# A change to a kernel

A Trainium2 kernel in Tile for eight cores. Each change is traced through the code before it is run; then its result is given, and at the end why.

## The inputs

From the reference program:

~~~python
D_MODEL = 2048
BATCH = 1
SEQ = 256
DEPTH = 1
CHUNK = 64
N_META = 16
LEFT_PAD = CHUNK - N_META
Q_BLOCK = 128
MLA_HEADS = 16
Q_LORA = 512
KV_LORA = 512
QK_NOPE = 128
QK_ROPE = 64
V_HEAD = 128
MLA_WIDTH = MLA_HEADS * V_HEAD
MLA_SCALE = (QK_NOPE + QK_ROPE) ** -0.5
RET_HEADS = 8
RET_DK = 256
RET_DV = 256
RET_WIDTH = RET_HEADS * RET_DV
ROPE_BASE = 10000.0
IN_SIZES = (Q_LORA, KV_LORA, QK_ROPE, RET_HEADS * RET_DK, RET_HEADS * RET_DK, RET_WIDTH, RET_WIDTH, D_MODEL, D_MODEL)
IN_WIDTH = sum(IN_SIZES)
N_GROUPS = 4
EXPERTS_PER_GROUP = 8
N_EXPERTS = N_GROUPS * EXPERTS_PER_GROUP
TOP_K = 2
D_FF_EXPERT = 512
MOE_BLOCK = 128
ALPHA = (2.0 * DEPTH) ** 0.25
BETA = (8.0 * DEPTH) ** -0.25
LN_EPS = 1e-5
kernel_name = 'hybrid_mla_retention_hmoe_deepnorm'
_drawn_inputs = setup_float32
def setup_float32(seed: int = 0) -> dict:
    key = jax.random.key(0)
    ks = jax.random.split(key, 24)
    f32 = jnp.float32
    def nrm(k, shape, scale):
        return jax.random.normal(k, shape, f32) * scale
    return {
        'x': nrm(ks[0], (BATCH, SEQ, D_MODEL), 1.0),
        'meta': nrm(ks[1], (N_META, D_MODEL), 1.0),
        'ln_in_g': 1.0 + nrm(ks[2], (D_MODEL,), 0.02),
        'ln_in_b': nrm(ks[3], (D_MODEL,), 0.02),
        'w_in': nrm(ks[4], (DEPTH, D_MODEL, IN_WIDTH), D_MODEL ** -0.5),
        'w_uq': nrm(ks[5], (DEPTH, Q_LORA, MLA_HEADS * (QK_NOPE + QK_ROPE)), Q_LORA ** -0.5),
        'w_ukv': nrm(ks[6], (DEPTH, KV_LORA, MLA_HEADS * (QK_NOPE + V_HEAD)), KV_LORA ** -0.5),
        'cq_g': 1.0 + nrm(ks[7], (DEPTH, Q_LORA), 0.02),
        'ckv_g': 1.0 + nrm(ks[8], (DEPTH, KV_LORA), 0.02),
        'ret_gn_g': 1.0 + nrm(ks[9], (DEPTH, RET_WIDTH), 0.02),
        'w_pa': nrm(ks[10], (DEPTH, MLA_WIDTH, D_MODEL), BETA * MLA_WIDTH ** -0.5),
        'w_pb': nrm(ks[11], (DEPTH, RET_WIDTH, D_MODEL), BETA * RET_WIDTH ** -0.5),
        'w_out': nrm(ks[12], (DEPTH, D_MODEL, D_MODEL), BETA * D_MODEL ** -0.5),
        'ln1_g': 1.0 + nrm(ks[13], (DEPTH, D_MODEL), 0.02),
        'ln1_b': nrm(ks[14], (DEPTH, D_MODEL), 0.02),
        'w_group': nrm(ks[15], (DEPTH, D_MODEL, N_GROUPS), D_MODEL ** -0.5),
        'b_group': nrm(ks[16], (DEPTH, N_GROUPS), 0.01),
        'w_expert': nrm(ks[17], (DEPTH, D_MODEL, N_EXPERTS), D_MODEL ** -0.5),
        'b_expert': nrm(ks[18], (DEPTH, N_EXPERTS), 0.01),
        'w1': nrm(ks[19], (DEPTH, N_EXPERTS, D_MODEL, D_FF_EXPERT), D_MODEL ** -0.5),
        'w3': nrm(ks[20], (DEPTH, N_EXPERTS, D_MODEL, D_FF_EXPERT), D_MODEL ** -0.5),
        'w2': nrm(ks[21], (DEPTH, N_EXPERTS, D_FF_EXPERT, D_MODEL), BETA * D_FF_EXPERT ** -0.5),
        'ln2_g': 1.0 + nrm(ks[22], (DEPTH, D_MODEL), 0.02),
        'ln2_b': nrm(ks[23], (DEPTH, D_MODEL), 0.02),
    }
def setup_float32(seed=0):
    import zlib
    import numpy as np
    out = dict(_drawn_inputs(seed))
    spreads = {}
    factors = {'w_uq': 2.671,
     'cq_g': 8.0,
     'ckv_g': 8.0,
     'ret_gn_g': 32.166,
     'b_expert': 16.603,
     'ln2_g': 22.495,
     'ln2_b': 22.981,
     'b_group': 40.806}
    for name, (base, spread) in spreads.items():
        noise = np.random.default_rng([zlib.crc32(name.encode()), seed]).standard_normal(out[name].shape)
        drawn = base * np.exp(spread * noise) if base else spread * noise
        out[name] = __import__('jax').numpy.asarray(drawn.astype(out[name].dtype))
    for name, factor in factors.items():
        out[name] = (out[name] * factor).astype(out[name].dtype)
    return out
def setup_inputs():
    return {k: jnp.asarray(v).astype(jnp.bfloat16) for k, v in setup_float32(0).items()}
~~~

## The kernel

This version passes the check below. Parts that the changes do not touch are left out, as marked.

~~~python
import numpy as np
import ml_dtypes
import concourse.bass as bass
import concourse.tile as tile
from concourse import mybir
from concourse.kernels.custom_comms.mesh import (
    tile_mesh_allgather_device,
    tile_mesh_alltoall_device,
)
F32 = mybir.dt.float32
BF16 = mybir.dt.bfloat16
H16 = mybir.dt.float16
U32 = mybir.dt.uint32
ALU = mybir.AluOpType
ACT = mybir.ActivationFunctionType
AX = mybir.AxisListType
NC = 8
GROUPS = [list(range(NC))]
D = 2048
KT = 16
NX = 256
NM = 16
NT = NX + NM
EPS = 1e-5
ALPHA = 2.0 ** 0.25
MLA_SCALE = 192.0 ** -0.5
CAP = 64
ROUND = CAP
ARENA = 36 * 1024 + 512 + 20 * 8192
DEPTH_Q = 4
PAYF = NT // 2 + 4
O_RQ = 1088
O_RK = O_RQ + 2048
O_RV = O_RK + 2048
O_RG = O_RV + 2048
O_GA = O_RG + 2048
O_GB = O_GA + 2048
def input_shard_spec():
    ax = ("core_a", "core_b", "hbm")
    return {
# ... lines 41 to 47 left out
        "w1": (None, ax, None, None),
        "w3": (None, ax, None, None),
        "w2": (None, ax, None, None),
    }
def _positions():
    pos = np.zeros(NT)
    pos[:NX] = NM + np.arange(NX)
    pos[NX:] = np.arange(NM)
    return pos
def _rope(dim):
    inv = 10000.0 ** (-np.arange(0, dim, 2, dtype=np.float64) / dim)
    ang = inv[:, None] * _positions()[None, :]
    return np.cos(ang), np.sin(ang)
def _consts():
# ... lines 62 to 67 left out
    e["blk"][:] = (q[:, None] == q[None, :]) / D
    e["ident"] = np.ascontiguousarray(np.eye(128).astype(np.float16)).view(np.float32)
    selk = np.zeros((24, 6, 128))
    for i in range(6):
        for p in range(128):
            selk[i * 4 + p % 4, i, p] = 1
    selk = selk.reshape(24, -1)
    cb, sb = _rope(256)
    rt = {"cosb": cb, "sinb": sb}
    ca, sa = _rope(64)
    rt["cosa"] = np.concatenate([ca] * 4, 0)
    rt["sina"] = np.concatenate([-sa, -sa, sa, sa], 0)
    ind = np.zeros((2, 128))
    ind[0, :64] = 1
# ... lines 82 to 85 left out
    for t in range(2):
        for j in range(2):
            mneg[j, t, :] = np.where(tok_chunk > 2 * t + j, -1e30, 0.0)
    bf["mneg"] = mneg.reshape(2, -1)
    pa = np.zeros((128, 128))
    pb = np.zeros((128, 128))
    for blk in range(4):
        for i in range(32):
            pa[(blk // 2) * 32 + i, blk * 32 + i] = 1
            pb[(1 - blk // 2) * 32 + i, blk * 32 + i] = 1
    hf["perma"], hf["permb"] = pa, pb
    hf["upper"] = np.triu(np.ones((128, 128)), 1) - 4096.0 * np.eye(128)
    band = np.zeros((128, 135))
    for p in range(128):
        band[p, 7 + 8 * (p % 16)] = 1
    hf["band"] = band
    f["iota"] = np.broadcast_to(np.where(np.arange(CAP) < ROUND, np.arange(CAP) - 4096.0, 1e6), (128, CAP))
    f["io32"] = np.broadcast_to(np.arange(32), (128, 32))
    f["grp32"] = np.broadcast_to(np.arange(32) // 8, (128, 32))
    hm = np.zeros((128, 2))
    for p in range(128):
        hm[p, (p // 32) % 2] = 1
    f["hmask"] = hm
    dec = np.zeros((8, 128, 2, NX))
    n = np.arange(NX)
    for h in range(8):
        g = 1.0 - 2.0 ** (-5.0 - h)
        d = n[None, :] - np.arange(128)[:, None]
        dec[h, :, 0, :] = np.where(d >= 0, g ** np.maximum(d, 0), 0.0) / 16.0
        dec[h, :NM, 1, :] = g ** (16 + n[None, :] - np.arange(NM)[:, None]) / 16.0
    return bf, hf, f, e, selk, dec.astype(np.float32), rt
def _pack(parts, dt):
    offs, cols, o = {}, [], 0
    for k, v in parts.items():
        offs[k] = (o, v.shape[1])
        cols.append(v)
        o += v.shape[1]
    return offs, np.ascontiguousarray(np.concatenate(cols, 1).astype(dt))
PLACED = {
    "selk": (0, 6.3, 1536), "lnr": (0, 6.3, 1024), "cfl": (0, 9, 520), "rt": (0, 5, 2176), "dec": (0, 3, 1024), "decm": (0, 3, 1024), "wr": (0, 8, 1280), "cb": (0, 5, 1344), "ch": (0, 17, 1038), "est": (0, 17, 768),
    "wre": (0, 3, 1024), "wrg": (0, 3, 128), "ones": (0, 9, 256),
    "lnv0": (0, 1, 1024), "lnv1": (0, 1, 1024), "lnv2": (6.3, 8, 1024), "lnv3": (6.3, 8, 1024), "lnv4": (6.3, 17, 1024), "lnv5": (6.3, 17, 1024),
    "xo": (0, 0, 1024), "xm": (0, 0, 1024), "l0h": (0, 0, 1024), "lmh": (0, 0, 1024), "l0hr": (0, 1, 1024), "lmhr": (0, 3, 512),
    "l0t1": (0, 1, 2048), "lmt1": (0, 0, 2048), "l1t1": (8, 9, 2048), "l2t1": (17, 17, 2048), "sqj": (0, 17, 1024),
    "hall": (0, 6, 8192), "payf": (1, 2, 560), "csq": (1, 1, 1088), "callf": (0, 4, 4480), "h0": (1, 8, 2048),
    "sd": (3, 3, 1536), "kvt": (4, 6, 3072), "qn": (4, 5, 1024), "qrh": (4, 5, 1024), "kn": (5, 5, 1088), "krw": (2, 2, 544), "kro": (2, 5, 544),
    "rot_rq": (2, 3, 1024), "rot_rk": (2, 3, 1088), "rvT": (2, 3, 1088), "rv": (2, 3, 1536), "gT": (3, 4, 2048), "wrp": (3, 4, 2048), "oT": (3, 6, 2048),
    "qr": (4, 5, 512), "prb0": (5, 6, 1088), "prb1": (5, 6, 1088), "gate_ga": (5, 6.6, 1024), "gate_gb": (6, 6.3, 1024), "m_pb": (6.3, 7, 2048), "m_pa": (6.6, 7, 2048),
    "pT0": (6, 6, 1536), "pT1": (6, 6, 1536), "mT": (6.6, 7, 1024), "oall1": (3, 6.3, 8192), "oall0": (4, 6.6, 8192),
    "part": (7, 8, 8192), "recv": (6, 8, 8192), "l1r": (8, 8, 2048), "h1b": (8, 9, 1024), "h1all": (7, 16, 8192), "hr": (8, 8, 1024), "h1": (8, 17, 2048),
    "P": (9, 9, 1024), "PW": (9, 9, 1024), "xT": (9, 14, 8192), "PWT": (9, 16, 1024), "Y": (12, 16, 8192), "part2": (9, 17, 8192), "recv2": (14, 17, 8192),
    "P2": (14.5, 14.5, 1024), "PW2": (14.5, 14.5, 1024), "PWT2": (14.5, 14.5, 1024), "xT2": (14.5, 14.5, 8192), "Y2": (14.5, 14.5, 8192),
    "x1_0": (14.5, 14.5, 8192), "x1_1": (14.5, 14.5, 8192), "x3_0": (14.5, 14.5, 8192), "x3_1": (14.5, 14.5, 8192),
    "x2_0_0": (14.5, 14.5, 8192), "x2_0_1": (14.5, 14.5, 8192), "x2_1_0": (14.5, 14.5, 8192), "x2_1_1": (14.5, 14.5, 8192),
    "l2r": (17, 17, 2048), "yo": (17, 17, 1024), "yall0": (16, 17, 4096), "yall1": (16, 17, 4096),
    "w_c": (0, 2.1, 8192), "w_rq": (0, 2, 8192), "w_rk": (0, 2.1, 8192), "w_rv": (0, 2.2, 8192), "w_rg": (0, 3, 8192), "w_lat": (0, 4, 8192), "w_ga": (0, 5, 8192), "w_gb": (0, 6, 8192),
    "w_pb": (0, 6.3, 8192), "w_pa": (0, 6.6, 8192), "w_o": (0, 7, 8192),
}
FIRST_EXPERT_STAGE = 2.2
STAGES = [0, 1, 2, 2.1, 2.2, 3, 4, 5, 6, 6.3, 6.6, 7, 8, 9, 10, 11, 12, 13, 14, 14.5, 15, 16, 17]
class Plan:
    def __init__(self, size):
        self.size, self.placed, self.base = size, {}, 0
    def find(self, n, p0, p1):
        busy = sorted((o, o + m) for o, m, q0, q1 in self.placed.values() if q0 <= p1 and p0 <= q1 and o + m > self.base)
        at = self.base
        for lo, hi in busy:
            if lo - at >= n:
                break
            at = max(at, hi)
        return at if at + n <= self.size else None
    def add(self, name, n, p0, p1):
        n = -(-n // 32) * 32
        at = self.find(n, p0, p1)
        assert at is not None, f"no room for {name}"
        self.placed[name] = (at, n, p0, p1)
    def close_small(self):
        self.base = max(o + m for o, m, _, _ in self.placed.values())
    def add_early(self, name, n, p0, p1):
        for p in [q for q in STAGES if p0 <= q <= p1]:
            if self.find(n, p, p1) is not None:
                self.add(name, n, p, p1)
                return p
        raise AssertionError(f"no room for {name}")
def kernel(tc, ins, outs):
    nc = tc.nc
    out = outs[0]
    cbf, chf, cf, ce, cselk, cdec, crt = _consts()
    obf, abf = _pack(cbf, ml_dtypes.bfloat16)
    ohf, ahf = _pack(chf, np.float16)
    of, af = _pack(cf, np.float32)
    ort, art = _pack(crt, np.float16)
    oe, ae = _pack(ce, np.float32)
    d_e = nc.inline_tensor(ae, "cst_e")
    d_sk = nc.inline_tensor(np.ascontiguousarray(cselk.astype(ml_dtypes.bfloat16)), "cst_sk")
    d_oh = nc.inline_tensor(np.ascontiguousarray(np.eye(8).astype(ml_dtypes.bfloat16)), "cst_oh")
# ... lines 182 to 187 left out
    with (
        tc.sbuf_pool(name="const", bufs=1) as cp,
        tc.sbuf_pool(name="act", bufs=1) as ap,
        tc.sbuf_pool(name="tmp", bufs=2) as tp,
        tc.sbuf_pool(name="tq", bufs=5) as tq,
        tc.sbuf_pool(name="arena", bufs=1) as ar,
        tc.psum_pool(name="ps", bufs=8) as pp,
    ):
        _n = [0]
        def psum(dt=F32):
            _n[0] += 1
            return pp.tile([128, 2048 // (4 if dt == F32 else 2)], dt, name=f"ps{_n[0]}", tag="ps")
        plan = Plan(ARENA)
        for nm, (p0, p1, n) in sorted(PLACED.items(), key=lambda kv: (kv[1][2] >= 8192, kv[1][0] - kv[1][1], -kv[1][2])):
            if n >= 8192 and not plan.base:
                plan.close_small()
            plan.add(nm, n, p0, p1)
        order = []
        for pr_ in range(2):
            for e in (2 * pr_, 2 * pr_ + 1):
                order += [(f"w{x}_{e}_{half}", 10 + e + pr_) for half in range(2) for x in (1, 3)]
            order += [(f"w2_{2 * pr_ + ee}_{half}", 12 + 3 * pr_) for half in range(2) for ee in range(2)]
        loads, stage = {}, FIRST_EXPERT_STAGE
        for nm, last in order:
            stage = plan.add_early(nm, 8192, stage, last)
            loads.setdefault(stage, []).append(nm)
        def A(shape, dt, name):
            if name not in plan.placed:
                return ap.tile(shape, dt, name=name)
            return ar.tile(shape, dt, name=name, offset=plan.placed[name][0])
        wexp = {}
        def start_stage(p):
            for nm in loads.get(p, ()):
                x, e, half = nm[1], int(nm[3]), int(nm[5])
                t = A([128, 4096], BF16, nm)
                if x == "2":
                    v = t[:].rearrange("p (f c) -> p f c", f=4)
                    wexp[nm] = v
                    if e % 2:
                        for c2 in range(2):
                            for ee in (e - 1, e):
                                src = ins["w2"][0, ee, :, half * 1024:(half + 1) * 1024].rearrange("(f p) c -> p f c", p=128)
                                for f in range(2):
                                    sl = (slice(None), slice(2 * f, 2 * f + 2), slice(c2 * 512, (c2 + 1) * 512))
                                    wdma(wexp[f"w2_{ee}_{half}"][sl], src[sl])
                else:
                    v = t[:].rearrange("p (k c) -> p k c", k=KT)
                    wload(v, ins["w" + x][0, e, :, half * 256:(half + 1) * 256].rearrange("(k p) c -> p k c", p=128))
                wexp[nm] = v
        _e = [0]
        def evac(out_ap, in_ap):
            _e[0] += 1
            if _e[0] % 2:
                nc.vector.tensor_copy(out_ap, in_ap)
            else:
                nc.scalar.copy(out_ap, in_ap)
        issued = []
        gate = []
        small = []
        def wdma(out_ap, in_ap):
            i = nc.sync.dma_start(out=out_ap, in_=in_ap)
            if len(issued) >= DEPTH_Q:
                tc.add_manual_dep(
                    i.ins, issued[-DEPTH_Q].ins.name,
                    mybir.DependencyInfo(mybir.DependencyClass.Sync, mybir.DependencyReason.DATA))
            while gate:
                tc.add_manual_dep(
                    i.ins, gate.pop().ins.name,
                    mybir.DependencyInfo(mybir.DependencyClass.Sync, mybir.DependencyReason.DATA))
            issued.append(i)
            if small:
                o, src = small.pop(0)
                nc.sync.dma_start(out=o, in_=src)
        def wload(t3, src):
            n = t3.shape[1]
            if n >= 4:
                for q in range(4):
                    sl = slice(q * n // 4, (q + 1) * n // 4)
                    wdma(t3[:, sl], src[:, sl])
            else:
                m = t3.shape[2] // 2
                for j in range(n):
                    for q in range(2):
                        sl = slice(q * m, (q + 1) * m)
                        wdma(t3[:, j, sl], src[:, j, sl])
        est = A([128, ae.shape[1]], F32, "est")
        blkm = est[:, oe["blk"][0]:oe["blk"][0] + 128]
        ident = est[:, oe["ident"][0]:oe["ident"][0] + 64].bitcast(H16)
        selk = A([24, 6, 128], BF16, "selk")
        lnr = A([24, 512], BF16, "lnr")
        lnames = ("ln_in_g", "ln_in_b", "ln1_g", "ln1_b", "ln2_g", "ln2_b")
        def lnload(eng, i):
            nm = lnames[i]
            v = ins[nm][:] if nm.startswith("ln_in") else ins[nm][0, :]
            eng.dma_start(out=lnr[i * 4:(i + 1) * 4], in_=v.rearrange("(c n) -> c n", c=4))
        xo = A([128, 512], BF16, "xo")
        nc.sync.dma_start(out=xo[:], in_=ins["x"][0].rearrange("i (c n) -> (i c) n", c=4))
        nc.scalar.dma_start(out=selk[:].rearrange("p i m -> p (i m)"), in_=d_sk[:, :])
        lnload(nc.scalar, 0)
        lnload(nc.scalar, 1)
        nc.sync.dma_start(out=est[:], in_=d_e[:, :])
        w_in = ins["w_in"]
        def win_cols(off, n):
            return w_in[0, :, bass.ds(off, n)].rearrange("(k p) c -> p k c", p=128)
        wc = A([128, 4096], BF16, "w_c")
        wc3 = wc[:].rearrange("p (k c) -> p k c", k=KT)
        pid = nc.sync.partition_id()
        wdma(wc3[:, :, 128:192], w_in[0, :, 1024:1088].rearrange("(k p) c -> p k c", p=128))
        wdma(wc3[:, :, 0:128], win_cols(pid * 128, 128))
        xm = A([64, 512], BF16, "xm")
        nc.scalar.dma_start(out=xm[:], in_=ins["meta"][:, :].rearrange("i (c n) -> (i c) n", c=4))
        vec8 = A([8, 128], BF16, "vec8")
        nc.sync.dma_start(out=vec8[0:4], in_=ins["cq_g"][0, :].rearrange("(k p) -> k p", p=128))
        nc.sync.dma_start(out=vec8[4:8], in_=ins["ckv_g"][0, :].rearrange("(k p) -> k p", p=128))
        oh = A([8, 1], BF16, "oh")
        nc.sync.dma_start(out=oh[:], in_=d_oh[bass.ds(pid, 1), :].rearrange("o p -> p o"))
        wmain = {}
        def load_main(nm, src):
            t = A([128, 4096], BF16, "w_" + nm)
            t3 = t[:].rearrange("p (k c) -> p k c", k=KT)
            wload(t3, src)
            wmain[nm] = t3
        def CB(k):
            if k == "ident":
                return ident
            if k in ohf:
                o, n = ohf[k]
                return ch[:, o:o + n]
            o, n = obf[k]
            return cb[:, o:o + n]
        def CF(k):
            if k in ort:
                o, n = ort[k]
                return rt[:, o:o + n]
            o, n = of[k]
            return cfl[:, o:o + n]
        nhalf = A([128, 1], F32, "nh")
        nc.vector.memset(nhalf[:], -0.5)
        onef = A([128, 1], F32, "onef")
        nc.vector.memset(onef[:], 1.0)
# ... lines 328 to 331 left out
        def rsqrt(ap_, n=1):
            nc.gpsimd.tensor_tensor(ap_, ap_, nhalf[0:ap_.shape[0], 0:1].broadcast_to([ap_.shape[0], n]), op=ALU.pow)
        epsr = A([1, 4], F32, "epsr")
        nc.vector.memset(epsr[:], 0.0)
# ... lines 336 to 340 left out
        def spread(i):
            p = psum()
            rows = 8 if i < 2 else 24
            nc.tensor.matmul(p[:], selk[0:rows, i, :], lnr[0:rows], start=True, stop=True)
            tl = A([128, 512], BF16, f"lnv{i}")
            nc.scalar.copy(tl[:], p[:])
            lnv.append(tl)
        def ln_tail(src, s2, n, nm, g, ei):
# ... lines 349 to 354 left out
            rs = A([128, 1], F32, nm + "rs")
            var = nc.vector.scalar_tensor_tensor(rs[0:n], mn[0:n, 0:1], mn[0:n, 2:3], mn[0:n, 1:2], op0=ALU.mult, op1=ALU.add)
            rsqrt(rs[0:n])
            t1 = A([128, 512], F32, nm + "t1")
            cen = nc.vector.scalar_tensor_tensor(t1[0:n], src, mn[0:n, 0:1], g, op0=ALU.subtract, op1=ALU.mult)
            tc.add_manual_dep(
                cen.ins, var.ins.name, mybir.DependencyInfo(mybir.DependencyClass.NoSync, mybir.DependencyReason.DATA))
            return t1, rs
        spread(0)
        spread(1)
        sqj = A([128, 512], H16, "sqj")
        def ln_in(src, n, nm, after=None):
            s2 = A([128, 2], F32, nm + "s2")
            red = nc.vector.tensor_reduce(s2[0:n, 0:1], src, axis=AX.X, op=ALU.add)
            if after is not None:
                tc.add_manual_dep(
                    red.ins, after.ins.name, mybir.DependencyInfo(mybir.DependencyClass.NoSync, mybir.DependencyReason.DATA))
            nc.scalar.activation(sqj[0:n], src, ACT.Square, accum_out=s2[0:n, 1:2])
            t1, rs = ln_tail(src, s2[0:n], n, nm, lnv[0][0:n], 0)
            h16 = A([128, 512], H16, nm + "h")
            hw = nc.vector.scalar_tensor_tensor(h16[0:n], t1[0:n], rs[0:n, 0:1], lnv[1][0:n], op0=ALU.mult, op1=ALU.add)
            hr = A([128, 4 * n], H16, nm + "hr")
            hr4 = hr[:].rearrange("p (j c i) -> p j i c", j=4, c=4)
            for b in range(2):
                pt = psum(H16)
                for j in range(2):
                    nc.tensor.transpose(pt[:, j * n:(j + 1) * n], h16[0:n, (2 * b + j) * 128:(2 * b + j + 1) * 128], ident[0:n, 0:n])
                pt4 = pt[:, 0:2 * n].rearrange("p (j i c) -> p j i c", j=2, c=4)
                ev = (nc.scalar.copy if b else nc.vector.tensor_copy)(hr4[:, 2 * b:2 * b + 2], pt4)
            return t1, rs, hr, ev, hw
        t1_0, rs_0, hr0, ev0, hw0 = ln_in(xo[:], 128, "l0")
        hallt = A([128, NC, 512], H16, "hall")
        tile_mesh_allgather_device(tc, hallt[:], hr0[:], "R p f -> S p R f", replica_groups=GROUPS)
        ch = A([128, ahf.shape[1]], H16, "ch")
        cfl = A([128, af.shape[1]], F32, "cfl")
        cb = A([2, abf.shape[1]], BF16, "cb")
        rt = A([128, art.shape[1]], H16, "rt")
        dec = A([128, NX], F32, "dec")
        decm = A([NM, NX], F32, "decm")
        gnr = A([2, 128], BF16, "gnr")
        wr = A([128, 4, 4, 40], BF16, "wr")
        nc.vector.memset(wr[:], 0.0)
        wrg = A([128, 4, 4, 4], BF16, "wrg")
        wre = A([128, 4, 4, 32], BF16, "wre")
        rb = A([1, 40], BF16, "rb")
        nc.vector.memset(rb[:], -1e30)
        nc.sync.dma_start(out=rt[:], in_=d_rt[:, :])
        nc.sync.dma_start(out=ch[:], in_=d_hf[:, :])
        small += [
            (cb[:], d_bf[:, :]),
            (dec[:], d_dec[bass.ds(pid, 1), :, :].rearrange("o p n -> p (o n)")),
            (decm[:], d_dm[bass.ds(pid, 1), :, :].rearrange("o p n -> p (o n)")),
            (gnr[:], ins["ret_gn_g"][0, :].rearrange("(j p) -> j p", j=2)),
            (cfl[:], d_f[:, :]),
            (wrg[:], ins["w_group"][0].rearrange("(c p j) e -> p c j e", c=4, j=4)),
            (wre[:], ins["w_expert"][0].rearrange("(c p j) e -> p c j e", c=4, j=4)),
            (rb[:, 0:4], ins["b_group"][0:1, :]),
            (rb[:, 8:40], ins["b_expert"][0:1, :]),
        ]
        small += [(lnr[i * 4:(i + 1) * 4], ins[lnames[i]][0, :].rearrange("(c n) -> c n", c=4)) for i in range(2, 6)]
        gate.append(ev0)
        load_main("rq", win_cols(pid * 256 + O_RQ, 256))
# ... lines 417 to 421 left out
        wukv = wlat[:, 1536:3584].rearrange("p (s c) -> p s c", s=4)
        wdma(wuq, ins["w_uq"][0].rearrange("(s p) c -> p s c", p=128))
        wdma(wukv, ins["w_ukv"][0].rearrange("(s p) c -> p s c", p=128))
        nc.gpsimd.tensor_copy(wr[:, :, :, 0:4], wrg[:])
        nc.gpsimd.tensor_copy(wr[:, :, :, 8:40], wre[:])
        load_main("ga", win_cols(pid * 256 + O_GA, 256))
        load_main("gb", win_cols(pid * 256 + O_GB, 256))
        for nm in ("pb", "pa"):
            load_main(nm, ins["w_" + nm][0].rearrange("(k p) c -> p k c", p=128))
        wo = A([128, 4096], BF16, "w_o")
        wo3 = wo[:].rearrange("p (j c) -> p j c", j=2)
        wload(wo3, ins["w_out"][0].rearrange("(j p) c -> p j c", p=128))
        _, _, hm, _, _ = ln_in(xm[:], 64, "lm", hw0)
        hv = hallt[:].rearrange("p r (j c i) -> p r j c i", j=4, c=4)
        hmv = hm[:].rearrange("p (j c i) -> p j c i", j=4, c=4)
        def hx(k):
            c, j = divmod(k, 4)
            return hv[:, :, j, c, :]
        def o3(p_ap):
            return p_ap.rearrange("p (r i) -> p r i", r=8)
        def projT(w3, c0, m, meta):
            px = psum()
            for k in range(KT):
                nc.tensor.matmul(o3(px[0:m, 0:NX]), w3[:, k, c0:c0 + m], hx(k), start=k == 0, stop=k == KT - 1)
            if not meta:
                return px, None
            pm = psum()
            for k in range(KT):
                nc.tensor.matmul(pm[0:m, 0:NM], w3[:, k, c0:c0 + m], hmv[:, k % 4, k // 4, :], start=k == 0, stop=k == KT - 1)
            return px, pm
        start_stage(1)
# ... lines 453 to 474 left out
        h0 = A([128, 512], F32, "h0")
        nc.vector.scalar_tensor_tensor(h0[:], t1_0[:], rs_0[:, 0:1], lnv[1][:], op0=ALU.mult, op1=ALU.add)
        start_stage(2)
        def rope_key():
            px, pm = projT(wc3, 128, 64, True)
            krw = A([64, NT], H16, "krw")
            nc.scalar.copy(krw[:, 0:NX], px[0:64, 0:NX])
            nc.scalar.copy(krw[:, NX:NT], pm[0:64, 0:NM])
            krA, krB = psum(), psum()
            nc.tensor.matmul(krA[:, 0:NT], CB("perma")[0:64], krw[:], start=True, stop=True)
            nc.tensor.matmul(krB[:, 0:NT], CB("permb")[0:64], krw[:], start=True, stop=True)
            kro = A([128, NT], H16, "kro")
            rope_mix(kro[:], krA[:, 0:NT], krB[:, 0:NT], CF("cosa"), CF("sina"), NT)
            return kro
        def rope_mix(dst, A, B, cos, sin, n):
            t1 = tq.tile([128, NT], F32, name="rt1", tag="t")
            t2 = tq.tile([128, NT], F32, name="rt2", tag="t")
            nc.vector.tensor_tensor(t1[:, :n], A, cos, op=ALU.mult)
            nc.vector.tensor_tensor(t2[:, :n], B, sin, op=ALU.mult)
            nc.vector.tensor_tensor(dst, t1[:, :n], t2[:, :n], op=ALU.add)
        rot = {}
        for nm, n in (("rq", NX), ("rk", NT)):
            r = A([128, 2, n], H16, "rot_" + nm)
            ph = [projT(wmain[nm], half * 128, 128, n == NT) for half in range(2)]
            for i, lo, w in ((0, 0, NX), (1, NX, NM)):
# ... lines 500 to 503 left out
                tt = [tq.tile([128, NT], F32, name=f"q{j}", tag="t") for j in range(4)]
# ... lines 505 to 514 left out
        for half in range(2):
# ... lines 516 to 537 left out
        for half in range(2):
            px, _ = projT(wmain["rg"], half * 128, 128, False)
            th = tq.tile([128, NX], F32, name="gth", tag="t")
# ... lines 541 to 552 left out
        for t in range(2):
# ... lines 554 to 557 left out
            st = tp.tile([128, 6], F32, name="gst", tag="gst")
            mv = tp.tile([128, 2], F32, name="gmv", tag="gmv")
            nc.vector.bn_stats(st[:], po[:, 0:256])
            nc.vector.bn_aggr(mv[:], st[:])
            rs = tp.tile([128, 1], F32, name="grs", tag="grs")
            nc.vector.tensor_scalar(rs[:], mv[:, 1:2], EPS, None, op0=ALU.add)
            rsqrt(rs[:])
            ob = tp.tile([128, 256], H16, name="ob", tag="ob")
# ... lines 566 to 615 left out
        for h in range(2):
            for t in range(2):
# ... lines 618 to 622 left out
                mx = tp.tile([128, 1], F32, name="mx", tag="mx")
                nc.vector.tensor_reduce(mx[:], pS[:, 0:NT], axis=AX.X, op=ALU.max, negate=True)
                nb = tp.tile([128, 1], F32, name="nb", tag="nb")
                nc.vector.tensor_tensor(nb[:], mx[:], r5[:, t:t + 1], op=ALU.mult)
                pr = tq.tile([128, NT], F32, name="pr", tag="t")
                sm = tp.tile([128, 1], F32, name="sm", tag="sm")
                nc.scalar.activation(pr[:], pS[:, 0:NT], ACT.Exp, bias=nb[:, 0:1], scale=r5[:, t:t + 1], accum_out=sm[:])
                ri = tp.tile([128, 1], F32, name="ri", tag="ri")
# ... lines 631 to 637 left out
        def merge_gate(nm):
            g = A([128, 2, NX], H16, "gate_" + nm)
            for j in range(2):
                pg, _ = projT(wmain[nm], j * 128, 128, False)
                nc.scalar.activation(g[:, j, :], pg[:, 0:NX], ACT.Tanh, scale=0.5)
            gt[nm] = g
        def merge_proj(b, nm, gn):
            m = A([128, 2, NX], F32, "m_" + nm)
            o4 = oall[b][:].rearrange("p r (j n) -> p (r j) n", j=2)
            for j in range(2):
                pm = psum()
                for k in range(KT):
                    nc.tensor.matmul(pm[:, 0:NX], wmain[nm][:, k, j * 128:(j + 1) * 128], o4[:, k, :], start=k == 0, stop=k == KT - 1)
                nc.vector.scalar_tensor_tensor(m[:, j, :], gt[gn][:, j, :], 1.0, pm[:, 0:NX], op0=ALU.add, op1=ALU.mult)
            return m
# ... lines 653 to 655 left out
        for h in range(2):
# ... lines 657 to 664 left out
            nc.scalar.copy(pT[h][:, 1, 128:NX], pPT[:, 256:384])
            nc.scalar.copy(pT[h][:NM, 2, :], pPT[:NM, 384:640])
        for h in range(2):
            po = psum()
# ... lines 669 to 682 left out
        for j in range(2):
            nc.vector.tensor_tensor(mT[:, j, :], ma[:, j, :], mb[:, j, :], op=ALU.add)
        start_stage(7)
        part = A([128, 4096], H16, "part")
# ... lines 687 to 695 left out
        def fold(src, order):
            p = psum()
            for i, u in enumerate(order):
                nc.tensor.matmul(p[:], CB("band")[:, 7 - u:135 - u], src[:, i * 512:(i + 1) * 512], start=i == 0, stop=i == 7)
            return p
        def ln_res(pf, sc, res, nm, g, b, dst):
            r = A([128, 512], F32, nm + "r")
            s2 = A([128, 2], F32, nm + "s2")
            nc.vector.scalar_tensor_tensor(r[:], pf[:], sc, res, op0=ALU.mult, op1=ALU.add, accum_out=s2[:, 0:1])
            nc.scalar.activation(sqj[:], r[:], ACT.Square, accum_out=s2[:, 1:2])
            t1, rs = ln_tail(r[:], s2[:], 128, nm, g, 2)
            if dst is not None:
                nc.vector.scalar_tensor_tensor(dst, t1[:], rs[:, 0:1], b, op0=ALU.mult, op1=ALU.add)
            return t1, rs
        pf = fold(recv, range(8))
# ... lines 711 to 717 left out
        for b in range(2):
            pt = psum(H16)
            for j in range(2):
                nc.tensor.transpose(pt[:, j * 128:(j + 1) * 128], h1j[:, 2 * b + j, :], ident)
            pt4 = pt[:, 0:256].rearrange("p (j i c) -> p j i c", j=2, c=4)
            (nc.scalar.copy if b else nc.vector.tensor_copy)(hr4[:, 2 * b:2 * b + 2], pt4)
        T = 32
        pl, plb = psum(), psum()
        n = 0
        for j in range(4):
            for c in range(4):
                lhs = hr[:, j, c * 32:(c + 1) * 32]
                nc.tensor.matmul(plb[0:T, 0:40], lhs, wr[:, c, j, :], start=n == 0, stop=False)
                nc.tensor.matmul(pl[0:T, 0:40], lhs, wr[:, c, j, :], start=n == 0, stop=n == 15)
                n += 1
        nc.tensor.matmul(plb[0:T, 0:40], oneb[:], rb[:], start=False, stop=True)
# ... lines 734 to 740 left out
        nc.vector.tensor_scalar(eb[:], CF("grp32")[:T], gf[:, 0:1], -1e30, op0=ALU.not_equal, op1=ALU.mult)
        nc.vector.tensor_tensor(eb[:], eb[:], plb[0:T, 8:40], op=ALU.add)
        e8 = A([T, 8], F32, "e8")
        ei = A([T, 8], U32, "ei")
# ... lines 745 to 755 left out
        tw = A([T, 1], F32, "tw")
        nc.scalar.activation(tw[:], dl[:], ACT.Tanh, scale=0.5)
        gm = A([T, 1], F32, "gm")
        nc.vector.tensor_reduce(gm[:], pl[0:T, 0:4], axis=AX.X, op=ALU.max, negate=True)
# ... lines 760 to 767 left out
        S2 = A([T, 32], F32, "S2")
        nc.vector.scalar_tensor_tensor(S2[:], M0[:], 2.0, dM[:], op0=ALU.mult, op1=ALU.add)
        nc.vector.tensor_scalar(S2[:], S2[:], gp[:, 0:1], None, op0=ALU.mult)
        nc.vector.tensor_scalar(tw[:], tw[:], gp[:, 0:1], None, op0=ALU.mult)
        G = A([T, 32], F32, "G")
        nc.vector.scalar_tensor_tensor(G[:], dM[:], tw[:, 0:1], S2[:], op0=ALU.mult, op1=ALU.add)
        Gm = A([128, 2, 4], F32, "Gm")
        tile_mesh_alltoall_device(tc, Gm[:], G[:], "R (a t) (S e) -> S (R a) t e", sizes={"t": 2, "a": 16, "e": 4}, replica_groups=GROUPS, stream="gates")
# ... lines 776 to 783 left out
        def onehot(P, PW, src):
            nc.vector.tensor_tensor(
                P[:], CF("iota").unsqueeze(1).broadcast_to([128, 8, CAP]), src.unsqueeze(2).broadcast_to([128, 8, CAP]), op=ALU.is_equal)
            nc.vector.scalar_tensor_tensor(
                PW[:], P[:], 0.5, gflat.unsqueeze(2).broadcast_to([128, 8, CAP]), op0=ALU.mult, op1=ALU.mult)
        def gather(xT, P):
            Pt = P[:].rearrange("p (t e) s -> p t (e s)", t=2)
            for k in range(KT):
                px = psum()
                for t in range(2):
                    nc.tensor.matmul(px[:, 0:4 * CAP], h1all[:, t * D + k * 128:t * D + (k + 1) * 128], Pt[:, t, :], start=t == 0, stop=t == 1)
                evac(xT[:, k, :], px[:, 0:4 * CAP])
        def weights_T(PWT, PW):
            PWt = PW[:].rearrange("p (t e) s -> p t (e s)", t=2)
            pw = psum(H16)
            for pr_ in range(2):
                for t in range(2):
                    nc.tensor.transpose(pw[:, (pr_ * 2 + t) * 128:(pr_ * 2 + t + 1) * 128], PWt[:, t, pr_ * 128:(pr_ + 1) * 128], ident)
            nc.scalar.copy(PWT[:].rearrange("p a b n -> p (a b n)"), pw[:, 0:512])
        P = A([128, 8, CAP], H16, "P")
        PW = A([128, 8, CAP], H16, "PW")
        xT = A([128, KT, 4 * CAP], H16, "xT")
        PWT = A([128, 2, 2, 128], H16, "PWT")
        onehot(P, PW, pP[:, 0:8])
        gather(xT, P)
        weights_T(PWT, PW)
        h1 = A([128, 512], F32, "h1")
        nc.vector.scalar_tensor_tensor(h1[:], t1[:], rs[:, 0:1], lnv[3][:], op0=ALU.mult, op1=ALU.add)
        nc.vector.tensor_copy(pos[:], pP[:, 0:8])
        pn = psum()
# ... lines 814 to 819 left out
        Y = A([128, 2, D], H16, "Y")
        part2 = A([128, 4, 2, 512], H16, "part2")
        nc.gpsimd.memset(part2[:], 0.0)
        recv2 = A([128, 4096], H16, "recv2")
        def up(e, hh, w, xT):
            for half in range(2):
                pa_, pb_ = psum(), psum()
                for x, p in ((1, pa_), (3, pb_)):
                    tv = w(x, half)
                    for f in range(2):
                        for k in range(KT):
                            nc.tensor.matmul(p[:, f * CAP:(f + 1) * CAP], tv[:, k, f * 128:(f + 1) * 128], xT[:, k, e * CAP:(e + 1) * CAP], start=k == 0, stop=k == KT - 1)
                th = tq.tile([128, 2 * CAP], F32, name="eth", tag="t")
                nc.scalar.activation(th[:], pa_[:, 0:2 * CAP], ACT.Tanh, scale=0.5)
                nc.vector.scalar_tensor_tensor(th[:], th[:], 1.0, pa_[:, 0:2 * CAP], op0=ALU.add, op1=ALU.mult)
                nc.vector.tensor_tensor(hh[:, half * 2:half * 2 + 2, :].rearrange("p f s -> p (f s)"), th[:], pb_[:, 0:2 * CAP], op=ALU.mult)
        def down(pr_, hs, c, w2, Y):
            py = psum()
            for f in range(4):
                for ee in range(2):
                    nc.tensor.matmul(py[ee * 64:(ee + 1) * 64, :], hs[ee][:, f, :], w2(ee, c // 2)[:, f, (c % 2) * 512:(c % 2 + 1) * 512], start=f == 0, stop=f == 3)
            evac(Y[:, pr_, c * 512:(c + 1) * 512], py[:])
        def combine(c, PWT, Y):
            ps = []
            for t in range(2):
                p = psum()
                nc.tensor.matmul(p[:], ident, part2[:, c, t, :], start=True, stop=False)
                nc.tensor.matmul(p[:], PWT[:, 0, t, :], Y[:, 0, c * 512:(c + 1) * 512], start=False, stop=False)
                ps.append(p)
            yield
            for t in range(2):
                nc.tensor.matmul(ps[t][:], PWT[:, 1, t, :], Y[:, 1, c * 512:(c + 1) * 512], start=False, stop=True)
                evac(part2[:, c, t, :], ps[t][:])
            yield
        def send(c):
            tile_mesh_alltoall_device(
                tc, recv2[:, c * 1024:(c + 1) * 1024], part2[:, c].rearrange("p t n -> p (t n)"),
                "R (S a) f -> S (R a) f", replica_groups=GROUPS, stream=f"part{c}")
        def overflow_rounds():
            over = nc.values_load(mosti[0:1, 0:1], min_val=0, max_val=NX)
            with tc.If(over > ROUND):
                with tc.For_i(0, 3, 1):
                    nc.vector.tensor_scalar(pos[:], pos[:], -float(ROUND), None, op0=ALU.add)
                    P2 = A([128, 8, CAP], H16, "P2")
                    PW2 = A([128, 8, CAP], H16, "PW2")
                    xT2 = A([128, KT, 4 * CAP], H16, "xT2")
                    PWT2 = A([128, 2, 2, 128], H16, "PWT2")
                    Y2 = A([128, 2, D], H16, "Y2")
                    onehot(P2, PW2, pos[:])
                    gather(xT2, P2)
                    weights_T(PWT2, PW2)
                    for pr_ in range(2):
                        hs, w2s = [], {}
                        for ee in range(2):
                            e = 2 * pr_ + ee
                            w13 = {}
                            for half in range(2):
                                for x in (1, 3):
                                    t = A([128, 4096], BF16, f"x{x}_{half}")
                                    v = t[:].rearrange("p (k c) -> p k c", k=KT)
                                    nc.gpsimd.dma_start(out=v, in_=ins[f"w{x}"][0, e, :, half * 256:(half + 1) * 256].rearrange("(k p) c -> p k c", p=128))
                                    w13[x, half] = v
                                t = A([128, 4096], BF16, f"x2_{ee}_{half}")
                                v = t[:].rearrange("p (f c) -> p f c", f=4)
                                nc.gpsimd.dma_start(out=v, in_=ins["w2"][0, e, :, half * 1024:(half + 1) * 1024].rearrange("(f p) c -> p f c", p=128))
                                w2s[ee, half] = v
                            hh = tp.tile([128, 4, CAP], H16, name="hh2", tag=f"hx{ee}")
                            up(e, hh, lambda x, half: w13[x, half], xT2)
                            hs.append(hh)
                        for c in range(4):
                            down(pr_, hs, c, lambda ee, half: w2s[ee, half], Y2)
                    for c in range(4):
                        for _ in combine(c, PWT2, Y2):
                            pass
        for pr_ in range(2):
            hs = []
            for ee in range(2):
                e = pr_ * 2 + ee
                start_stage(10 + e + pr_)
                hh = tp.tile([128, 4, CAP], H16, name="hh", tag=f"hh{ee}")
                up(e, hh, lambda x, half: wexp[f"w{x}_{e}_{half}"], xT)
                hs.append(hh)
            if pr_:
                start_stage(14.5)
                overflow_rounds()
            start_stage(12 + 3 * pr_)
            for c in range(4):
                cmb = combine(c, PWT, Y)
                if pr_:
                    next(cmb)
                down(pr_, hs, c, lambda ee, half: wexp[f"w2_{2 * pr_ + ee}_{half}"], Y)
                if pr_:
                    next(cmb)
                    send(c)
        pf2 = fold(recv2, [t * 4 + c for c in range(4) for t in range(2)])
        yo = A([128, 512], BF16, "yo")
        o2 = out[0].rearrange("(q t) (c h n) -> q (t c) h n", t=2, c=4, h=2)
        t1, rs = ln_res(pf2, 1.0 / ALPHA, h1[:], "l2", lnv[4][:], lnv[5][:], None)
        for h in range(2):
            cs = slice(h * 256, (h + 1) * 256)
            nc.vector.scalar_tensor_tensor(yo[:, cs], t1[:, cs], rs[:, 0:1], lnv[5][:, cs], op0=ALU.mult, op1=ALU.add)
            yall = A([128, 2048], BF16, f"yall{h}")
            tile_mesh_allgather_device(tc, yall[:], yo[:, cs], "R (a u) n -> S (R a) (u n)", sizes={"u": 8, "a": 16}, replica_groups=GROUPS, stream=f"half{h}")
            (nc.scalar if h else nc.sync).dma_start(out=o2[:, :, h, :], in_=yall[:].rearrange("p (u n) -> p u n", u=8))
~~~

## The check

Each version is built for the chip and then run in the instruction-level simulator with its race detector on. The run must end, and the outputs must be finite and agree with the reference within bounds. A version can fail by a data race, a semaphore race, a deadlock, NaN or inf, wrong values, a read of memory that it has not written, or a refusal by the build. The simulator fills memory that was never written with NaN and refuses most reads of bytes that still belong to an earlier tile. Tile gives a tile its slot at its first write; tiles of one tag take their slots in the order in which the code first writes them, while other ready work may be reordered; a deadlock over slots is found when the kernel is built.

## Change 1, to the kernel above

~~~diff
--- before.py
+++ after.py
@@ -122,7 +122,7 @@
         o += v.shape[1]
     return offs, np.ascontiguousarray(np.concatenate(cols, 1).astype(dt))
 PLACED = {
-    "selk": (0, 6.3, 1536), "lnr": (0, 6.3, 1024), "cfl": (0, 9, 520), "rt": (0, 5, 2176), "dec": (0, 3, 1024), "decm": (0, 3, 1024), "wr": (0, 8, 1280), "cb": (0, 5, 1344), "ch": (0, 17, 1038), "est": (0, 17, 768),
+    "selk": (0, 6.3, 1536), "lnr": (0, 6.3, 1024), "cfl": (0, 14.5, 520), "rt": (0, 5, 2176), "dec": (0, 3, 1024), "decm": (0, 3, 1024), "wr": (0, 8, 1280), "cb": (0, 5, 1344), "ch": (0, 17, 1038), "est": (0, 17, 768),
     "wre": (0, 3, 1024), "wrg": (0, 3, 128), "ones": (0, 9, 256),
     "lnv0": (0, 1, 1024), "lnv1": (0, 1, 1024), "lnv2": (6.3, 8, 1024), "lnv3": (6.3, 8, 1024), "lnv4": (6.3, 17, 1024), "lnv5": (6.3, 17, 1024),
     "xo": (0, 0, 1024), "xm": (0, 0, 1024), "l0h": (0, 0, 1024), "lmh": (0, 0, 1024), "l0hr": (0, 1, 1024), "lmhr": (0, 3, 512),
@@ -135,7 +135,7 @@
     "part": (7, 8, 8192), "recv": (6, 8, 8192), "l1r": (8, 8, 2048), "h1b": (8, 9, 1024), "h1all": (7, 16, 8192), "hr": (8, 8, 1024), "h1": (8, 17, 2048),
     "P": (9, 9, 1024), "PW": (9, 9, 1024), "xT": (9, 14, 8192), "PWT": (9, 16, 1024), "Y": (12, 16, 8192), "part2": (9, 17, 8192), "recv2": (14, 17, 8192),
     "P2": (14.5, 14.5, 1024), "PW2": (14.5, 14.5, 1024), "PWT2": (14.5, 14.5, 1024), "xT2": (14.5, 14.5, 8192), "Y2": (14.5, 14.5, 8192),
-    "x1_0": (14.5, 14.5, 8192), "x1_1": (14.5, 14.5, 8192), "x3_0": (14.5, 14.5, 8192), "x3_1": (14.5, 14.5, 8192),
+    "hrow": (14.5, 14.5, 1024), "hx0": (14.5, 14.5, 512), "hx1": (14.5, 14.5, 512), "x13_0": (14.5, 14.5, 16384), "x13_1": (14.5, 14.5, 16384),
     "x2_0_0": (14.5, 14.5, 8192), "x2_0_1": (14.5, 14.5, 8192), "x2_1_0": (14.5, 14.5, 8192), "x2_1_1": (14.5, 14.5, 8192),
     "l2r": (17, 17, 2048), "yo": (17, 17, 1024), "yall0": (16, 17, 4096), "yall1": (16, 17, 4096),
     "w_c": (0, 2.1, 8192), "w_rq": (0, 2, 8192), "w_rk": (0, 2.1, 8192), "w_rv": (0, 2.2, 8192), "w_rg": (0, 3, 8192), "w_lat": (0, 4, 8192), "w_ga": (0, 5, 8192), "w_gb": (0, 6, 8192),
@@ -282,10 +282,10 @@
             eng.dma_start(out=lnr[i * 4:(i + 1) * 4], in_=v.rearrange("(c n) -> c n", c=4))
         xo = A([128, 512], BF16, "xo")
         nc.sync.dma_start(out=xo[:], in_=ins["x"][0].rearrange("i (c n) -> (i c) n", c=4))
+        lnload(nc.scalar, 0)
+        nc.sync.dma_start(out=est[:], in_=d_e[:, :])
         nc.scalar.dma_start(out=selk[:].rearrange("p i m -> p (i m)"), in_=d_sk[:, :])
-        lnload(nc.scalar, 0)
-        lnload(nc.scalar, 1)
-        nc.sync.dma_start(out=est[:], in_=d_e[:, :])
+        lnload(nc.sync, 1)
         w_in = ins["w_in"]
         def win_cols(off, n):
             return w_in[0, :, bass.ds(off, n)].rearrange("(k p) c -> p k c", p=128)
@@ -872,19 +872,26 @@
                         hs, w2s = [], {}
                         for ee in range(2):
                             e = 2 * pr_ + ee
-                            w13 = {}
+                            hr_ = A([CAP, 512], H16, "hrow")
                             for half in range(2):
-                                for x in (1, 3):
-                                    t = A([128, 4096], BF16, f"x{x}_{half}")
-                                    v = t[:].rearrange("p (k c) -> p k c", k=KT)
-                                    nc.gpsimd.dma_start(out=v, in_=ins[f"w{x}"][0, e, :, half * 256:(half + 1) * 256].rearrange("(k p) c -> p k c", p=128))
-                                    w13[x, half] = v
+                                v = A([128, KT, 512], BF16, f"x13_{half}")
+                                for x in (0, 1):
+                                    nc.gpsimd.dma_start(out=v[:, :, x * 256:(x + 1) * 256], in_=ins[("w1", "w3")[x]][0, e, :, half * 256:(half + 1) * 256].rearrange("(k p) c -> p k c", p=128))
                                 t = A([128, 4096], BF16, f"x2_{ee}_{half}")
-                                v = t[:].rearrange("p (f c) -> p f c", f=4)
-                                nc.gpsimd.dma_start(out=v, in_=ins["w2"][0, e, :, half * 1024:(half + 1) * 1024].rearrange("(f p) c -> p f c", p=128))
-                                w2s[ee, half] = v
-                            hh = tp.tile([128, 4, CAP], H16, name="hh2", tag=f"hx{ee}")
-                            up(e, hh, lambda x, half: w13[x, half], xT2)
+                                w2s[ee, half] = t[:].rearrange("p (f c) -> p f c", f=4)
+                                nc.gpsimd.dma_start(out=w2s[ee, half], in_=ins["w2"][0, e, :, half * 1024:(half + 1) * 1024].rearrange("(f p) c -> p f c", p=128))
+                                p = psum()
+                                for k in range(KT):
+                                    nc.tensor.matmul(p[0:CAP, :], xT2[:, k, e * CAP:(e + 1) * CAP], v[:, k, :], start=k == 0, stop=k == KT - 1)
+                                th = tq.tile([128, 256], F32, name="oth", tag="t")
+                                nc.scalar.activation(th[0:CAP], p[0:CAP, 0:256], ACT.Tanh, scale=0.5)
+                                nc.vector.scalar_tensor_tensor(th[0:CAP], th[0:CAP], 1.0, p[0:CAP, 0:256], op0=ALU.add, op1=ALU.mult)
+                                nc.vector.tensor_tensor(hr_[:, half * 256:(half + 1) * 256], th[0:CAP], p[0:CAP, 256:512], op=ALU.mult)
+                            hh = A([128, 4, CAP], H16, f"hx{ee}")
+                            pt = psum(H16)
+                            for f in range(4):
+                                nc.tensor.transpose(pt[:, f * CAP:(f + 1) * CAP], hr_[:, f * 128:(f + 1) * 128], ident[0:CAP, 0:CAP])
+                            nc.scalar.copy(hh[:].rearrange("p f s -> p (f s)"), pt[:, 0:4 * CAP])
                             hs.append(hh)
                         for c in range(4):
                             down(pr_, hs, c, lambda ee, half: w2s[ee, half], Y2)
~~~

### Trace

**Step 1. Hunks in order.**
- `PLACED`: `cfl` lives to 14.5 instead of 9.
- `PLACED`: `x1_*`/`x3_*` (4 × 8192) become `x13_0`, `x13_1` (2 × 16384), and `hrow` (1024), `hx0`, `hx1` (512 each) are added at 14.5.
- Startup loads: `lnload(nc.scalar, 0)` and `est` move ahead of `selk`, and `lnload(…, 1)` moves to the sync queue.
- Overflow body: `up(...)` becomes token-major matmuls into `p[0:CAP, :]`, an activation through a `tq` tile, `hr_`, four transposes and a copy into `hh`, which leaves pool `tp` for the arena.

**Step 2. Can the small region grow through `cfl`?** The sort key is the negative span, then size. `cfl` rounds from 520 to 544.
- Old: `ch` 0–1056, `sqj` –2080, `est` –2848, `lnv4` –3872, `lnv5` –4896, `h1` –6944, `cfl` –7488, `ones` –7744.
- New: the same first three, then `cfl` 2848–3392 (span 14.5 precedes 10.7), `lnv4` –4416, `lnv5` –5440, `h1` –7488, `ones` 7488–7744.

The hole before stage 6.3 was 2848–6944 and is now 3392–7488, 4096 bytes both times. Between 6.3 and 8 it is 2048 both times. Later tiles ending by stage 9 therefore meet equal holes in the same order, and their placement above 7744 is unchanged.

**Step 3. What of tiles that live past 9?** `PWT` (9, 16) met `cfl` at stage 9 in the old plan too. `yall0`, `yall1`, `l2t1`, `l2r`, `yo` start at 16 or later, where the new `cfl` is gone; their sum with the long-lived tiles is about 20 KiB. At 14.5, `P2`, `PW2`, `PWT2`, `hrow`, `hx0`, `hx1` add 5120 bytes to about 10 KiB. Stage 3 alone adds up to 34208 bytes of the 37376 beside twenty 8192-byte blocks, so the late stages cannot set `base`. The small region does not grow.

**Step 4. Do two 16384-byte runs fit?** Big tiles all start at `base` plus a multiple of 8192. At 14.5, only `h1all`, `part2`, `Y`, `recv2` are placed before the zero-span tiles. The key puts the x13 pair first, then `xT2`, `Y2` and four `x2_*`. The count is 4 + 4 + 2 + 4 = 14 blocks, as before (4 + 2 + 4 + 4). Four occupied blocks leave pairs easily, and the six singles fill holes below. The expert prefetch tiles live through 14.5 are the four `w2_2`/`w2_3` halves, against six remaining blocks. `find` can serve them.

**Step 5. Startup loads.** Does `spread` read `lnr` before both halves land? `spread(0)` and `spread(1)` use `lnr[0:rows]` with rows 8. Rows 0–3 come from scalar, rows 4–7 from `lnload(nc.sync, 1)`, both written earlier in program order under the same tile. The queues do not order each other, but the matmul depends on both writes through the tile's recorded accesses, so Tile puts waits on both. `est` is still written before `ident` feeds the first transpose. `wdma` counts only its own entries in `issued`, so the direct loads change no manual dependency.

**Step 6. Shapes of the new operands.** `x13`: 16 × 512 × 2 = 16384 bytes. `hrow`: 512 × 2 = 1024. `hx`: 4 × 64 × 2 = 512. All match `PLACED`. For `x` 0 the DMA writes `v[:, :, 0:256]` from `w1`, for `x` 1 `v[:, :, 256:512]` from `w3`; together they cover the tile, 512-byte runs, no cast. Nothing in `v` is left unwritten when the matmul reads `v[:, k, :]`.

**Step 7. Matmul by hand.** k = 0: stationary `xT2[:, 0, e*64:(e+1)*64]` is 128 × 64, moving `v[:, 0, :]` 128 × 512, output `p[0:64, 0:512]`, one 2 KiB bank with `start`. k = 7 accumulates; k = 15 stops. Only one group is open in that bank. The PSUM limit in the Trainium skill, 512 fp32 columns in one bank, is met exactly. The fp16/bf16 pair is the mixture `up` used with roles exchanged, and neither operand is fp32.

**Step 8. Activation.** `tanh(p/2)` goes to `th[0:64]` in `tq` (256 columns, below NT = 272). Then (`th` + 1) × `p[:, 0:256]`, then × `p[:, 256:512]` into `hr_`. Each vector instruction has one PSUM tensor input, which is the maximum that the Trainium skill's PSUM page allows; the other input starts at partition 0 in SBUF. The value is twice silu times the w3 product, and `PW2` carries the 0.5, as before. Reads by scalar and vector of the same bank are chained through `th`, so no collision can occur there.

**Step 9. Indices of the transpose.** half 0 fills columns 0–255 and half 1 columns 256–511, so all of `hr_` is written before the transposes. f = 0 reads columns 0–127; f = 3 reads 384–511. `pt[:, f*64:(f+1)*64]` receives 128 × 64 fp16, with the identity cut to 64 × 64. The output count of 64 is even and every run starts on a 4-byte boundary, so the paired two-byte writes land in place. The copy takes 256 columns into `hh` as (f, s). In `up`, f index `half*2+f` held the same hidden rows, so `down` contracts `hs[ee][:, f, :]` against matching `w2` rows.

**Step 10. Reuse across trips.** Can single-slot `hx0`, `hx1` or `hrow` wait on themselves? For e = 0, `hrow` is read by four transposes, emitted before e = 1 writes it. `hx0` and `hx1` are read by the four `down` calls of pair 0, emitted before pair 1 writes them. e = 3 is the same case, and the next `For_i` trip comes after the back edge. `x13_0` for e = 1 must await e = 0's matmuls, which are emitted before e = 1 writes it. Every release precedes its successor's write, so no cycle forms. PSUM takes one tile per half plus `pt`, fewer than the pair `up` held.

**Step 11. Names and bytes.** `hr_` does not shadow `hr`; `p`, `v`, `th`, `pt` are local to the function. The lambda in `down` reads `w2s`, filled for both `ee`. `onehot` reads `iota` in `cfl` at 14.5, and its reservation now covers that read. The omitted `_consts` lines do not touch these operands.

**Step 12. Weighing.** No fault was reached on any path. The riskiest access is `hh` read by `down`, whose layout is closed by `hr_[:, f * 128:(f + 1) * 128]` matching `w2`'s `(f p)` order. The packing change is the second risk, closed by the counts of steps 2 to 4. The forecast is that the version builds, runs and agrees with the reference.

Verdict before the run: it passes the check (chance of passing: 87 in 100).

### Result

The version passed the check.

## Why change 1 passed

A near version deadlocked:

~~~text
concourse.bass_interp.DeadlockException: Deadlock detected!
Tile hx0_2205 (needed by I-2211, InstTensorCopy from kernel.py::894) is waiting for a slot of tag 'offset=6944 bytes=512 bufs=1 align_bytes=32' of pool 'arena' (bufs=1); live tiles on the bytes of that tag's free slots: cfl_190.
Tile x2_0_0_2316 (needed by I-2317, InstDMACopy from kernel.py::882) is waiting for a slot of tag 'offset=116160 bytes=8192 bufs=1 align_bytes=32' of pool 'arena' (bufs=1); all of that tag's slots are held by x2_0_0_2156.
[cut]
~~~

From that version to this one:

~~~diff
--- before.py
+++ after.py
@@ -123,5 +123,5 @@
     return offs, np.ascontiguousarray(np.concatenate(cols, 1).astype(dt))
 PLACED = {
-    "selk": (0, 6.3, 1536), "lnr": (0, 6.3, 1024), "cfl": (0, 9, 520), "rt": (0, 5, 2176), "dec": (0, 3, 1024), "decm": (0, 3, 1024), "wr": (0, 8, 1280), "cb": (0, 5, 1344), "ch": (0, 17, 1038), "est": (0, 17, 768),
+    "selk": (0, 6.3, 1536), "lnr": (0, 6.3, 1024), "cfl": (0, 14.5, 520), "rt": (0, 5, 2176), "dec": (0, 3, 1024), "decm": (0, 3, 1024), "wr": (0, 8, 1280), "cb": (0, 5, 1344), "ch": (0, 17, 1038), "est": (0, 17, 768),
     "wre": (0, 3, 1024), "wrg": (0, 3, 128), "ones": (0, 9, 256),
     "lnv0": (0, 1, 1024), "lnv1": (0, 1, 1024), "lnv2": (6.3, 8, 1024), "lnv3": (6.3, 8, 1024), "lnv4": (6.3, 17, 1024), "lnv5": (6.3, 17, 1024),
~~~

The place most easily broken is the arena byte range under the new `hx0` tile. `onehot(P2, PW2, pos[:])` reads `CF("iota")`, a slice of `cfl`, inside the overflow body at stage 14.5, and that body stands in `For_i`. So `cfl` is still live while the body's tiles are written.

In the near version `cfl` was declared `(0, 9, 520)`. `find` treats placements as clashing only where their stage spans overlap, so a 14.5 tile could be given `cfl`'s bytes. The message shows it: `hx0_2205` waits for `offset=6944 bytes=512`, and the live tile there is `cfl_190`. The second wait, `x2_0_0_2316` behind `x2_0_0_2156`, is likely a consequence: `down` reads the older `x2_0_0` together with `hs[0]`, which is `hx0`.

The line `"cfl": (0, 14.5, 520)` makes the spans overlap, so `find` must give `hx0` and `cfl` different bytes. The rule comes from the code (`Plan.find`) and the message. The passing kernel before the change had the same understated span, but its `hh2` came from pool `tp`, and no tile placed at 14.5 was reported on `cfl`'s bytes; that its layout merely missed them is likely.

On a chip. No chip run of this version is shown, and a pass in the simulator leaves that open.

The trace in hindsight. Steps 2 and 11 decided it: step 11 says `onehot` reads `iota` in `cfl` at 14.5 and that its reservation covers the read. Step 12 ranks this packing second and `hh`'s layout first; the near run shows that the span was the real danger.

Step 2's offsets recount correctly: 6944 + 544 = 7488, and 6944 is the offset in the message, though the old `cfl` offset was computed for the earlier plan.

Step 10 is loosely worded but not wrong in "PSUM takes one tile per half plus `pt`, fewer than the pair `up` held": per expert that is 3 against 4 tiles allocated, and per half 1 against the 2 of `up`. Either count is fewer, so the conclusion stands. Step 3's "about 10 KiB" is too high: before the six zero-span tiles, the small tiles placed at 14.5 sum to 8512 bytes, which only widens its margin. The pass settles that the arena fits and no slot wait closes a cycle.

To carry over. When tiles are added to a hand-written lifetime table, check that every older tile read in that stage, constants included, has a declared span reaching its last read; an understated span can be harmless until a new tile is packed onto its bytes.
